# A change to a kernel

A Trainium2 kernel in raw Bass. Each change is traced through the code before it is run; then its result is given, and at the end why.

## The inputs

From the reference program:

~~~python
D_MODEL = 2048
BATCH = 1
SEQ = 256
DEPTH = 1
N_META = 16
BLOCK_Q = 128
ROPE_THETA = 500000.0
EPS = 1e-6
N_DIFF_HEADS = 8
DIFF_HEAD_DIM = 64
DIFF_V_DIM = 2 * DIFF_HEAD_DIM
DIFF_ROT_DIM = DIFF_HEAD_DIM // 4
N_FOX_HEADS = 8
FOX_HEAD_DIM = 128
N_BRANCH = 2
DIFF_QK_W = N_DIFF_HEADS * 2 * DIFF_HEAD_DIM
DIFF_V_W = N_DIFF_HEADS * DIFF_V_DIM
FOX_W = N_FOX_HEADS * FOX_HEAD_DIM
W_IN_SPLITS = (DIFF_QK_W, DIFF_QK_W, DIFF_V_W, FOX_W, FOX_W, FOX_W, N_FOX_HEADS, D_MODEL, D_MODEL)
W_IN_COLS = sum(W_IN_SPLITS)
PEER_HEADS = 8
PEER_N_KEYS = 128
PEER_N_EXPERTS = PEER_N_KEYS * PEER_N_KEYS
PEER_KEY_DIM = 128
PEER_HALF = PEER_KEY_DIM // 2
PEER_TOPK = 16
PEER_CHUNK = 128
kernel_name = 'hybrid_diff_fox_peer_meta'
_drawn_inputs = setup_inputs
def setup_inputs(seed: int = 0) -> dict:
    key = jax.random.key(seed)
    ks = jax.random.split(key, 24)
    f32 = jnp.float32
    nrm = lambda k, shape, sc: jax.random.normal(k, shape, f32) * sc
    L_ = DEPTH
    return {
        'x': nrm(ks[0], (BATCH, SEQ, D_MODEL), 1.0),
        'meta_tokens': nrm(ks[1], (N_META, D_MODEL), 1.0),
        'norm_mix_g': 1.0 + nrm(ks[2], (L_, D_MODEL), 0.02),
        'w_in': nrm(ks[3], (L_, D_MODEL, W_IN_COLS), D_MODEL ** -0.5),
        'b_forget': 2.0 + nrm(ks[4], (L_, N_FOX_HEADS), 0.5),
        'b_gate': nrm(ks[5], (L_, N_BRANCH, D_MODEL), 0.02),
        'diff_q_norm_g': 1.0 + nrm(ks[6], (L_, DIFF_HEAD_DIM), 0.02),
        'diff_k_norm_g': 1.0 + nrm(ks[7], (L_, DIFF_HEAD_DIM), 0.02),
        'fox_q_norm_g': 1.0 + nrm(ks[8], (L_, FOX_HEAD_DIM), 0.02),
        'fox_k_norm_g': 1.0 + nrm(ks[9], (L_, FOX_HEAD_DIM), 0.02),
        'lambda_q1': nrm(ks[10], (L_, DIFF_HEAD_DIM), 0.1),
        'lambda_k1': nrm(ks[11], (L_, DIFF_HEAD_DIM), 0.1),
        'lambda_q2': nrm(ks[12], (L_, DIFF_HEAD_DIM), 0.1),
        'lambda_k2': nrm(ks[13], (L_, DIFF_HEAD_DIM), 0.1),
        'diff_subln_g': 1.0 + nrm(ks[14], (L_, DIFF_V_DIM), 0.02),
        'w_branch_diff': nrm(ks[15], (L_, DIFF_V_W, D_MODEL), DIFF_V_W ** -0.5),
        'w_branch_fox': nrm(ks[16], (L_, FOX_W, D_MODEL), FOX_W ** -0.5),
        'w_out': nrm(ks[17], (L_, D_MODEL, D_MODEL), D_MODEL ** -0.5),
        'norm_peer_g': 1.0 + nrm(ks[18], (L_, D_MODEL), 0.02),
        'peer_w_query': nrm(ks[19], (L_, D_MODEL, PEER_HEADS * PEER_KEY_DIM), D_MODEL ** -0.5),
        'peer_sub_keys': nrm(ks[20], (L_, PEER_HEADS, 2, PEER_N_KEYS, PEER_HALF), PEER_HALF ** -0.5),
        'peer_expert_u': nrm(ks[21], (L_, PEER_N_EXPERTS, D_MODEL), D_MODEL ** -0.5),
        'peer_expert_v': nrm(ks[22], (L_, PEER_N_EXPERTS, D_MODEL), PEER_HEADS ** -0.5),
    }
def setup_inputs(seed=0):
    import zlib
    import numpy as np
    out = dict(_drawn_inputs(seed))
    spreads = {}
    factors = {'b_gate': 5.61,
     'diff_q_norm_g': 3.004,
     'diff_k_norm_g': 3.153,
     'fox_q_norm_g': 17.527,
     'fox_k_norm_g': 18.597,
     'lambda_q1': 6.328,
     'diff_subln_g': 9.302,
     'norm_peer_g': 11.389}
    for name, (base, spread) in spreads.items():
        noise = np.random.default_rng([zlib.crc32(name.encode()), seed]).standard_normal(out[name].shape)
        drawn = base * np.exp(spread * noise) if base else spread * noise
        out[name] = __import__('jax').numpy.asarray(drawn.astype(out[name].dtype))
    for name, factor in factors.items():
        out[name] = (out[name] * factor).astype(out[name].dtype)
    return out
~~~

## The kernel

This version passes the check below. Parts that the changes do not touch are left out, as marked.

~~~python
import numpy as np
from contextlib import ExitStack
import concourse.bass as bass
from concourse import mybir
F32 = mybir.dt.float32
F32R = mybir.dt.float32r
U32 = mybir.dt.uint32
BF16 = mybir.dt.bfloat16
ACT = mybir.ActivationFunctionType
ALU = mybir.AluOpType
AX = mybir.AxisListType
ds = bass.ds
P = 128
D = 2048
KC = D // P
META = 16
T = 256
L = META + T
HEADS = 8
PER_HEAD = 10
NK = 128
TOPK = 16
NSEL = HEADS * TOPK
TD = 192
# ... lines 25 to 31 stand in the diff
NEG = -1e30
LOWEST = -3.0e38
B_W_IN = HEADS * PER_HEAD
B_BRANCH, B_OUT, B_QUERY, B_U, B_V = KC, KC, HEADS, NK, NK
F_BRANCH = B_W_IN
F_OUT = F_BRANCH + B_BRANCH
F_QUERY = F_OUT + B_OUT
F_U = F_QUERY + B_QUERY
F_V = F_U + B_U
BLOCKS = F_V + B_V
PIECES = [(0, 2), (2, 4), (4, 8), (8, 12), (12, 16)]
# ... lines 43 to 45 left out
KEYS = (META + P, META + 2 * P)
# ... lines 47 to 54 left out
    at, out = 0, {}
# ... lines 56 to 60 left out
    at, width = columns(CONSTS)
# ... lines 62 to 96 left out
def spread(ap, dim, n):
    shape = list(ap.shape)
    shape[dim] = n
    return ap.broadcast_to(shape)
class Chain:
    def __init__(self, eng, sem):
        self.eng, self.sem, self.base, self.n = eng, sem, 0, 0
# ... lines 104 to 114 left out
        self.base, self.n, self.per_turn = self.start + i * per_turn, 0, per_turn
    def leave(self, turns):
        assert self.n == self.per_turn, (self.n, self.per_turn)
        self.base, self.n = self.start + turns * self.per_turn, 0
def hybrid_layer(nc, stream, u_cols, u_rows, v_rows, x_t, params, consts, h1_rows, gates_at, out):
    with ExitStack() as ctx:
        def sb(name, cols, dt=F32):
            return ctx.enter_context(nc.sbuf_tensor(name, [P, cols], dt))
        def sem(name):
            return ctx.enter_context(nc.semaphore(name))
# ... lines 125 to 130 left out
        psum = ctx.enter_context(nc.psum_tensor("psum", [P, 8 * 512], F32))
        def bank(b, a=0, w=512):
            return psum[:, b * 512 + a:b * 512 + a + w]
# ... lines 134 to 136 left out
            def take(self, w):
                a = self.a
                self.a += w
                assert self.a <= self.b, (self.a, self.b)
                return arena[:, a:a + w]
# ... lines 142 to 159 left out
        C = {n: c_sb[:, a:a + w] for n, (a, w) in c_at.items()}
# ... lines 161 to 170 left out
        sums = [small[:, n * L:(n + 1) * L] for n in range(4)]
# ... lines 172 to 191 left out
        h1T = w2.take(KC * T).rearrange("p (k t) -> p k t", k=KC)
        br = [w2.take(T) for _ in range(2)]
        h2 = merged
# ... lines 195 to 198 left out
        qT = w3.take(HEADS * T).rearrange("p (h t) -> p h t", h=HEADS)
        st = Region(NK * TD - 8 * TD - 4 * HEADS * NK, NK * TD - 8 * TD).take(4 * HEADS * NK).rearrange(
# ... lines 201 to 206 left out
        best, index, gate_exp = (late.take(TOPK) for n in range(3))
        ju = late.take(TOPK).bitcast(U32)
        neg_best, gate_sum = late.take(1), late.take(2)
# ... lines 210 to 213 left out
        sparse_row, sparse_gate, dense_at, dense_gate, dots = (keep[:, n * ROWS:(n + 1) * ROWS] for n in range(5))
        sparse, dense = (keep[:, 2 * n * ROWS:2 * (n + 1) * ROWS].rearrange("p (z m) -> p z m", z=2) for n in range(2))
        sc = small[:, 0:2 * NK].rearrange("p (c n) -> p c n", c=2)
        sc_left = small[:, 256:256 + 2 * NK].rearrange("p (c n) -> p c n", c=2)
        cand, cand_left = small[:, 512:768], small[:, 768:1024]
        eq = small[:, 512:1024].rearrange("p (k c m) -> p k c m", k=TOPK, c=2)
        few = small[:, 1024:1024 + TOPK + 6]
        iota16 = few[:, 0:TOPK]
        token = [few[:, TOPK + b:TOPK + b + 1] for b in range(2)]
        coef = [few[:, TOPK + 2 + 2 * b:TOPK + 4 + 2 * b] for b in range(2)]
        few_from = C["iota16"]
# ... lines 225 to 233 stand in the diff
        zeros.take(HEADS * L)
        zeros = zeros.take(P)
        W = arena[:, 0:NK * TD].rearrange("p (c t) -> p c t", c=NK)
        xhi, xlo = (xr[:, n * KC * L:(n + 1) * KC * L].rearrange("p (k t) -> p k t", k=KC) for n in range(2))
        yhi, ylo = (xr[:, n * KC * T:(n + 1) * KC * T].rearrange("p (k t) -> p k t", k=KC) for n in range(2))
        z_all = xr[:, 0:2 * KC * T].rearrange("p (z g k t) -> p z k g t", z=2, g=T // TS, k=KC)
        zhi, zlo = (z_all[:, z] for z in range(2))
        z_sparse = xr[:, 0:2 * KC * T].rearrange("p (z g n) -> p z g n", z=2, g=T // TS)[:, :, TD // TS, :]
        lows = [wlo.rearrange("p (z n) -> p z n", z=2), z_sparse]
        W_AT = (2 * KC * T, 0)
        Whi = [xr[:, a:a + TD] for a in W_AT]
        Wlo = [xr[:, a + TD:a + 2 * TD] for a in W_AT]
# ... lines 246 to 264 stand in the diff
        landed = [sem(f"half_landed{s}") for s in range(4)]
        hi_done, lo_done, half_done = sem("hi_done"), sem("lo_done"), sem("half_multiplied")
        bank_free = sem("bank_free")
        loaded, x_loaded = sem("constants_loaded"), [sem(f"x_loaded{n}") for n in range(4)]
        first_loaded, params_loaded, sums_done = sem("first_constants_loaded"), sem("params_loaded"), sem("sums_done")
        wf_split, wf_rest = sem("forget_weights_hi"), sem("forget_weights_lo")
        sq_done, ms_done, std_done = sem("squares_done"), sem("mean_square_done"), sem("std_done")
        normed, split_hi, split_lo = sem("normed"), sem("x_hi_done"), sem("x_lo_done")
        forget_ps, forget_z, forget_e = sem("forget_logits"), sem("forget_z"), sem("forget_ln")
        forget_abs, cum_done, cum_moved, lam_dots, lam_exp = (
            sem("forget_abs"), sem("cum_done"), sem("cum_moved"), sem("lambda_dots"), sem("lambda_exp"))
        dve_s, act_s = sem("vector_chain"), sem("scalar_chain")
        head_ms, head_std, head_normed = sem("head_mean_square"), sem("head_std"), sem("head_normed")
        rot_done, roped = sem("rope_swapped"), sem("roped")
# ... lines 279 to 293 stand in the diff
        acc_moved, sparse_out, low_sb, res_sb, tail_moved = (
            sem("accumulator_moved"), sem("sparse_rows_summed"), sem("low_rows_in_sbuf"), sem("high_rows_in_sbuf"),
            [sem(f"low_rows_moved{n}") for n in range(2)])
        scattered = [sem(f"gates_scattered{b}") for b in range(2)]
        gates_in, scaled = [sem(f"gates_in{n}") for n in range(2)], sem("weights_gated")
        o_ms, o_std_done, heads_normed = sem("head_out_mean_square"), sem("head_out_std"), sem("head_out_normed")
        w_hi, w_lo = sem("expert_weight_hi"), sem("expert_weight_lo")
        rows_back = [sem(f"h1_rows_back{n}") for n in range(2)]
        out_sb, stored = sem("out_in_sbuf"), sem("stored")
        block = ctx.enter_context(nc.Block())
        def hi_half(act, base, k):
            s = k % 4
            act.wait_ge(landed[s], base * 4 + 16 * (k // 4 + 1))
            nc.scalar.activation(whi[:, s * HALF:(s + 1) * HALF], raw[:, s * HALF:(s + 1) * HALF],
                                 ACT.Copy).then_inc(hi_done, 1)
        def lo_half(dve, base, k):
            s = k % 4
            dve.wait_ge(hi_done, base + k + 1)
            nc.vector.tensor_tensor(wlo[:, k % 2 * HALF:(k % 2 + 1) * HALF], raw[:, s * HALF:(s + 1) * HALF],
                                    f(whi[:, s * HALF:(s + 1) * HALF]), ALU.subtract).then_inc(lo_done, 1)
        def hi_block(act, b):
            act.wait_ge(block_landed[b % 3], 16 * (b // 3 + (b % 3 == 2)))
            nc.scalar.activation(whi[:, b % 2 * D:(b % 2 + 1) * D], slots[b % 3], ACT.Copy).then_inc(hi_done, 2)
        def lo_block(dve, b):
            dve.wait_ge(hi_done, 2 * F_U + 2 * b + 2)
            dve.wait_ge(half_done, 2 * F_U + 2 * b - 2)
# ... lines 320 to 322 left out
        def _(sp):
            for k in range(0, KC, 4):
                sp.dma_start(xT[:, k:k + 4, :].rearrange("p k t -> p (k t)"),
                             x_t[:, k * L:(k + 4) * L]).then_inc(x_loaded[k // 4], 16)
                if k == 0:
                    sp.dma_start(c_sb[:, 0:FIRST_CONSTS], consts[:, 0:FIRST_CONSTS]).then_inc(first_loaded, 16)
# ... lines 329 to 333 left out
            sp.dma_start(p_sb, params).then_inc(params_loaded, 16)
            for s in range(2, 4):
                load(s, s)
            sp.dma_start(c_sb[:, FIRST_CONSTS:], consts[:, FIRST_CONSTS:]).then_inc(loaded, 16)
            with sp.Fori(0, F_U // 2) as i:
                for s in range(4):
                    sp.wait_ge(lo_done, i * 4 + (s + 1))
                    load(i * 4 + (4 + s), s)
            def load_block(b):
                sp.dma_start(slots[b % 3], u_blocks[b] if b < B_U else v_blocks[b - B_U]).then_inc(block_landed[b % 3], 16)
            def load_gates(p):
                sp.dma_start(gate_in[p % 2], gates_at[:, 2 * p:2 * p + 2, :].rearrange("p c t -> p (c t)")
                             ).then_inc(gates_in[p % 2], 16)
            def move_picks(h):
                sp.wait_ge(picked[1], h + 1)
                if h > 1:
                    sp.wait_ge(moved[h % 2], 64 * (h // 2))
                at = slice(h * NS, (h + 1) * NS)
                for dst, side in ((dense, 0), (sparse, 1)):
# ... lines 353 to 359 stand in the diff
                load_block(n + 3)
                for h in range(HEADS):
                    if n == (route_at(2 * h, 7) + 5) // 2:
                        move_picks(h)
                if n == B_U - 6:
                    sp.wait_ge(scattered[0], 16 * NSEL)
                    sp.wait_ge(scattered[1], 16 * ROWS)
                    for p in range(2):
                        load_gates(p)
                c = n - B_U
                if c % 2 == 0 and 0 <= c < B_V - 4:
                    sp.wait_ge(scaled, c + 2)
                    load_gates(c // 2 + 2)
            sp.wait_ge(lo_done, 2 * BLOCKS - 4)
            sp.dma_start(h1_low, h1_rows[:, 0:D]).then_inc(rows_back[0], 16)
            sp.wait_ge(lo_done, 2 * BLOCKS - 2)
            sp.dma_start(h1_high, h1_rows[:, D:2 * D]).then_inc(rows_back[1], 16)
            sp.wait_ge(row_used, 2 * ROWS)
            sp.dma_start(res[TS:P, :], acc[0:TS, :]).then_inc(acc_moved, 16)
            for n in range(4):
                sp.wait_ge(out_sb, n + 1)
                sp.dma_start(out[0:P, n * 512:(n + 1) * 512], arena[:, n * 512:(n + 1) * 512]).then_inc(stored, 16)
            sp.wait_ge(sparse_out, 2)
            sp.dma_start(out[TD:T, :], res[TS:P, :]).then_inc(stored, 16)
            for n in range(2):
                sp.wait_ge(out_sb, 5 + n)
                sp.dma_start(out[P:TD, n * HALF:(n + 1) * HALF],
                             res[0:TS, n * HALF:(n + 1) * HALF]).then_inc(stored, 16)
            sp.wait_ge(stored, 16 * 7)
            sp.wait_ge(rows_out, 16)
        @block.tensor
        def _(pe):
            mm = nc.tensor.matmul
# ... lines 393 to 407 left out
            def mul_block(base, k, b_free, acc, hi, lo, split=None):
                pe.wait_ge(bank_free, b_free)
                first, second = {}, {}
                if split is not None:
                    first, second = ({a - c: split + n + 1 for n, (a, b) in enumerate(PIECES) if c <= a < c + 8}
                                     for c in (0, 8))
                mul_half(base, k, acc, hi[0:8], lo[0:8], True, False, first)
                mul_half(base, k + 1, acc, hi[8:16], lo[8:16], False, True, second)
# ... lines 416 to 431 left out
            with pe.Fori(0, HEADS) as i:
# ... lines 433 to 438 left out
                for p in range(PER_HEAD):
                    wide = p in (1, 3, 4, 5)
                    hi, lo = kv if wide else qg
# ... lines 442 to 462 left out
                    if p == 6:
                        pe.wait_ge(head_normed, i * 2 + 2)
                        pe.wait_ge(cum_fixed, i + 1)
                        for n, keys in enumerate(KEYS):
                            acc = bank(4, n * KEYS[0], keys)
# ... lines 468 to 473 left out
                        nc.tensor.transpose(psum[0:META, b * 512:b * 512 + P], vT[j][:, 0:META], C["ident"])
# ... lines 475 to 486 left out
                            nc.tensor.transpose(bank(b, T + n * P, P), src[:, a + META:a + META + P], C["ident"])
# ... lines 488 to 503 left out
            hi, lo = [yhi[:, k, :] for k in range(KC)], [ylo[:, k, :] for k in range(KC)]
            def branch_block(i, q, split):
                pe.wait_ge(bank_free, i * 2 + (F_BRANCH + q + 1))
                base = i * 4 + 2 * F_BRANCH
# ... lines 508 to 521 left out
            with pe.Fori(0, B_OUT // 2 - 1) as i:
                for q in range(2, 4):
                    mul_block(i * 4 + 2 * F_OUT, 2 * q, i * 2 + (F_OUT + q + 1), bank(q - 2, 0, T), hi, lo)
                    h1_square(i * 2 + (q - 1), i * 2 + (q + 4), False, False)
            h1_square(KC - 1, KC + 4, False, True).then_inc(ms_done, 1)
            def h1_to_rows(b, at, first, end):
                for k in range(first, end):
                    last = nc.tensor.transpose(bank(at, (k - first) * P, P), h1T[:, k, b * P:(b + 1) * P], C["ident"])
                last.then_inc(rows_ps, 1)
            pe.wait_ge(bank_free, 2 + F_QUERY)
            h1_to_rows(1, 0, KC // 2, KC)
            h1_to_rows(0, 2, 0, KC)
            pe.wait_ge(std_done, 2)
# ... lines 535 to 564 stand in the diff
                pe.wait_ge(lo_done, base * 2 + 2 * b + 2)
                for c in range(KC):
                    last = mm(bank(at, 0, TD), low(q, c), zhi[:, c, 0:TD // TS, :], start=False, stop=c == KC - 1)
# ... lines 568 to 573 stand in the diff
            def value_block(base, c, first):
                q = c % 2
                hi_w = whi[:, q * D:(q + 1) * D]
                def part(b, j, at, weights, low_part, begin, end):
                    for n in range(2):
                        src = lows[q][:, j, n * 512:(n + 1) * 512] if low_part else hi_w[:, (2 * j + n) * 512:(2 * j + n + 1) * 512]
                        last = mm(at[:, (b * 4 + j * 2 + n) * 512:(b * 4 + j * 2 + n + 1) * 512], weights, src,
                                  start=begin, stop=end, skip_group_check=True)
# ... lines 582 to 592 stand in the diff
                pe.wait_ge(lo_done, base * 2 + 2 * F_V + 2 * c + 2)
# ... lines 594 to 601 stand in the diff
                for q in range(2):
                    value_block(i * 2, 2 + q, False)
        @block.scalar
        def _(act):
            A = nc.scalar.activation
# ... lines 607 to 611 left out
            hi_half(act, 0, 0)
# ... lines 613 to 615 left out
            A(rstd0, bank(7, 0, L), ACT.Sqrt, bias=eps).then_inc(std_done, 1)
            act.wait_ge(params_loaded, 16)
            A(wf_hi, C["w_forget"], ACT.Copy).then_inc(wf_split, 1)
            hi_half(act, 0, 1)
            act.nop().then_inc(bank_free, 2)
            act.nop().then_inc(o_ready, 1)
            for a, b in PIECES:
                act.wait_ge(normed, b)
                A(xhi[:, a:b, :], hn[:, a:b, :], ACT.Copy).then_inc(split_hi, 1)
# ... lines 625 to 628 left out
            A(z8, psum[0:HEADS, 6 * 512:6 * 512 + L], ACT.Identity, bias=C["b_forget"][0:HEADS, :]).then_inc(forget_z, 1)
            act.wait_ge(lam_dots, 1)
            A(scal[:, 4:6], scal[:, 2:4], ACT.Exp).then_inc(lam_exp, 1)
# ... lines 632 to 634 left out
            with act.Fori(0, HEADS) as i:
                names = ["dq", "dk", "fq", "fk"]
                for p in range(PER_HEAD):
# ... lines 638 to 648 left out
                    else:
                        g = i * 4 + (p - 6)
                        A(gates[:, ds(g, 1), :].rearrange("p a t -> p (a t)"), bank(p % 2, 0, T), ACT.Identity,
                          bias=C["b_gate"][:, ds(g, 1)]).then_inc(bank_free, 1)
# ... lines 653 to 658 left out
                    if p == 3:
                        act.wait_ge(cum_moved, 32 * HEADS)
                        first, second, minus = (C["rows01"][0:2, n:n + 1] for n in range(3))
                        A(cum_q[0:2, :], cum_rows[0:2, ds(i * L + META, T)], ACT.Identity, scale=first, bias=second)
                        A(cum_k[0:2, :], cum_rows[0:2, ds(i * L, L)], ACT.Identity, scale=minus,
                          bias=first).then_inc(cum_fixed, 1)
                    if p in (2, 4):
# ... lines 666 to 670 left out
                        A(qk_std[:, at:at + n], bank(3 if p == 2 else 4, 0, L), ACT.Sqrt,
                          bias=eps).then_inc(head_std, 1)
                    if p in (5, 6):
# ... lines 674 to 677 left out
                        for c in ((0, 1), (2,))[j]:
                            act.wait_ge(masked, i * 3 + c + 1)
                            for n, keys in enumerate(KEYS):
                                s = prob[c][:, n * KEYS[0]:n * KEYS[0] + keys]
                                last = A(s, s, ACT.Exp, scale=-1.0, bias=neg_max[:, 2 * c + n:2 * c + n + 1],
                                         accum_out=zsum[:, 2 * c + n:2 * c + n + 1])
# ... lines 684 to 697 left out
            def sigmoids(i, q):
# ... lines 699 to 714 left out
            for a, b in PIECES:
                if a == HEADS:
                    act.wait_ge(half_done, 2 * F_OUT)
                act.wait_ge(bank_free, 2 + F_BRANCH + b)
                A(yhi[:, a:b, :], merged[:, a:b, :], ACT.Copy).then_inc(split_hi, 1)
            branch_hi(last, 3)
            with act.Fori(0, B_OUT // 2) as i:
                for q in range(2):
                    for j in range(2):
                        act.wait_ge(half_done, i * 4 + (2 * F_OUT + 2 * q + j + 1))
                        if j:
                            act.wait_ge(bank_free, i * 2 + (F_OUT + q + 3))
                            A(h2_sq[:, ds(i * 2 + q, 1), :], h1T[:, ds(i * 2 + q, 1), :], ACT.Square
                              ).then_inc(sq_done, 1)
                        hi_half(act, i * 4 + 2 * F_OUT, 2 * q + 4 + j)
            A(scal[:, 8:9], C["one"][:, 0:1], ACT.Sqrt)
            act.wait_ge(ms_done, 2)
            A(rstd2, bank(7, 0, T), ACT.Sqrt, bias=eps).then_inc(std_done, 1)
            act.wait_ge(rows_ps, 1)
            A(rows[:, D + HALF:2 * D], bank(0, 0, HALF), ACT.Copy).then_inc(rows_act, 1)
            for a, b in PIECES:
                act.wait_ge(normed, KC + b)
                A(zhi[:, a:b], h2[:, a:b, :].rearrange("p k (g t) -> p k g t", t=TS), ACT.Copy).then_inc(split_hi, 1)
            act.wait_ge(rows_ps, 3)
            A(rows[:, 0:D], bank(2, 0, D), ACT.Copy)
# ... lines 740 to 787 stand in the diff
                A(one_weight(n), bank(U_BANKS[n % 4], TD, TD), ACT.Copy).then_inc(low_part, 1)
# ... lines 789 to 795 stand in the diff
                act.wait_ge(scaled, chunk + 1)
                A(Whi[q], one_weight(chunk), ACT.Copy)
                A(Wagain[q], one_weight(chunk)[:, P:TD], ACT.Copy).then_inc(w_hi, 1)
            for q in range(2):
                weight_hi(q, q)
            for c in range(B_V - 2):
# ... lines 802 to 808 stand in the diff
            for j in range(2):
                act.wait_ge(half_done, 2 * BLOCKS - 1 + j)
                A(low_rows[TS:P, j * HALF:(j + 1) * HALF], psum[TS:P, 2048 + j * HALF:2048 + (j + 1) * HALF],
                  ACT.Copy).then_inc(low_sb, 1)
                act.wait_ge(low_sb, j + 1)
                act.dma_start(low_rows[0:TS, j * HALF:(j + 1) * HALF],
                              low_rows[TS:P, j * HALF:(j + 1) * HALF]).then_inc(tail_moved[j], 16)
        @block.gpsimd
        def _(pool):
# ... lines 818 to 824 left out
            width = NK * TD // HEADS
            for h in range(HEADS):
                pool.wait_ge(o_ready, 2 * h + 1)
                pool.dma_start(blank[:, h * width:(h + 1) * width].rearrange("p (a n) -> p a n", n=P),
                               spread(zeros.unsqueeze(1), 1, width // P)).then_inc(zeroed, 16)
# ... lines 830 to 838 stand in the diff
                                        ).then_inc(row_in[s], 16)
            def scatter(b, at, gate):
                pool.indirect_dma_start(every, bass.IndirectOffsetOnAxis(at.bitcast(U32), 0), gate, None,
                                        compute_op=ALU.add).then_inc(scattered[b], 16)
            def scatter_first(h, k):
                if k == 0:
                    pool.wait_ge(picked[0], h + 1)
                    if h:
                        pool.wait_ge(scattered[0], 16 * TOPK * h)
                n = h * TOPK + k
                scatter(0, pick_at[:, n:n + 1], pick_gate[:, n:n + 1])
            def scatter_rest(h, k):
                if k == 0:
                    pool.wait_ge(moved[h % 2], 64 * (h // 2 + 1))
                    if h:
                        pool.wait_ge(scattered[1], 16 * NS * h)
# ... lines 855 to 874 stand in the diff
            ch = Chain(dve, dve_s)
            for n in range(4):
                dve.wait_ge(sq_done, n + 1)
                V.tensor_reduce(sums[n], hn[:, 4 * n:4 * n + 4, :].rearrange("p k t -> p t k"), AX.X,
                                ALU.add).then_inc(sums_done, 1)
            lo_half(dve, 0, 0)
            dve.wait_ge(std_done, 1)
            ch.link(V.reciprocal(rstd0, rstd0))
            def x_lo(n):
                a, b = PIECES[n]
                dve.wait_ge(split_hi, n + 1)
                V.tensor_tensor(xlo[:, a:b, :], hn[:, a:b, :], f(xhi[:, a:b, :]), ALU.subtract).then_inc(split_lo, 1)
            dve.wait_ge(params_loaded, 16)
            for n, (a, b) in enumerate(PIECES):
                for k in range(a, b):
                    V.scalar_tensor_tensor(hn[:, k, :], xT[:, k, :], C["g_mix"][:, k:k + 1], rstd0, ALU.mult,
                                           ALU.mult).then_inc(normed, 1)
# ... lines 892 to 920 left out
            V.tensor_tensor_scan(e_, C["one"][0:HEADS, :].broadcast_to([HEADS, L]), z, 0.0, ALU.mult, ALU.add).then_inc(cum_done, 1)
            with dve.Fori(0, HEADS) as i:
# ... lines 923 to 927 left out
                def mask_max(c, b):
                    for n, keys in enumerate(KEYS):
                        a = n * KEYS[0]
                        last = V.tensor_tensor_reduce(out=prob[c][:, a:a + keys], in0=bank(b, a, keys),
                                                      in1=C["mask"][:, a:a + keys], scale=-1.0, scalar=3e38,
                                                      op0=ALU.add, op1=ALU.min,
                                                      accum_out=neg_max[:, 2 * c + n:2 * c + n + 1])
# ... lines 935 to 1033 left out
            for n, (a, b) in enumerate(PIECES):
                if a == HEADS:
                    merge_product(last, 1, 1)
                    merge_sum(last, 1)
                    dve.wait_ge(bank_free, 2 + F_OUT)
                piece_lo(merged[:, a:b, :], n, 10)
            lo_half(dve, last * 4 + 2 * F_BRANCH, 5)
            with dve.Fori(0, B_OUT // 2) as i:
                for q in range(2):
                    for j in range(2):
                        dve.wait_ge(half_done, i * 4 + (2 * F_OUT + 2 * q + j + 1))
                        if j:
                            V.tensor_tensor(h1T[:, ds(i * 2 + q, 1), :].rearrange("p a t -> p (a t)"), bank(q, 0, T),
                                            xT[:, ds(i * 2 + q, 1), META:L].rearrange("p a t -> p (a t)"),
                                            ALU.add).then_inc(bank_free, 1)
                        lo_half(dve, i * 4 + 2 * F_OUT, 2 * q + j + 2)
            def h2_lo(n):
                a, b = PIECES[n]
                dve.wait_ge(split_hi, 15 + n + 1)
                V.tensor_tensor(zlo[:, a:b], h2[:, a:b, :].rearrange("p k (g t) -> p k g t", t=TS), f(zhi[:, a:b]),
                                ALU.subtract).then_inc(split_lo, 1)
            dve.wait_ge(bank_free, 2 + F_QUERY)
            dve.wait_ge(std_done, 2)
            ch.link(V.reciprocal(rstd2, rstd2))
            for n, (a, b) in enumerate(PIECES):
                for k in range(a, b):
                    V.scalar_tensor_tensor(h2[:, k, :], h1T[:, k, :], C["g_peer"][:, k:k + 1], rstd2, ALU.mult,
                                           ALU.mult).then_inc(normed, 1)
                if n:
# ... lines 1063 to 1078 stand in the diff
                if m == 0:
                    dve.wait_ge(sc_ready, t + 1)
                    ch.stand(0)
                    V.max(vals[:, 0, 0:8], sc[:, 0, :])
                    ch.link(V.max(vals[:, 1, 0:8], sc[:, 1, :]), True)
                    V.max_index(idxu[:, 0, 0:8], vals[:, 0, 0:8], sc[:, 0, :])
                if m == 1:
                    V.max_index(idxu[:, 1, 0:8], vals[:, 1, 0:8], sc[:, 1, :])
                    V.match_replace(sc_left[:, 0, :], vals[:, 0, 0:8], sc[:, 0, :], LOWEST)
                    ch.link(V.match_replace(sc_left[:, 1, :], vals[:, 1, 0:8], sc[:, 1, :], LOWEST), True)
# ... lines 1089 to 1092 left out
                if m == 3:
                    V.max_index(idxu[:, 1, 8:16], vals[:, 1, 8:16], sc_left[:, 1, :]).then_inc(sc_taken, 1)
                    dve.wait_ge(sc_taken, t + 2)
# ... lines 1096 to 1104 left out
                if m == 5:
# ... lines 1106 to 1108 left out
                    V.tensor_scalar(jh[:, 0, :], ju, 4, None, ALU.logical_shift_right).then_inc(best_ready, 1)
                    ch.link(V.tensor_scalar(jh[:, 1, :], ju, TOPK - 1, None, ALU.bitwise_and))
                if m == 6:
                    ch.link(V.tensor_copy(jf, jh))
                    ch.link(V.tensor_tensor(eq, spread(jf.rearrange("p c k -> p k c").unsqueeze(3), 3, TOPK),
                                            spread(spread(iota16.unsqueeze(1).unsqueeze(1), 1, TOPK), 2, 2),
                                            ALU.is_equal))
                if m == 7:
                    ch.link(V.tensor_tensor(eq, eq, spread(idxs.unsqueeze(1), 1, TOPK), ALU.mult))
                    ch.link(V.tensor_reduce(index, eq.rearrange("p k c m -> p k (c m)"), AX.X, ALU.add))
                    mine = slice(h * TOPK, (h + 1) * TOPK)
                    at = mixed[h][:, 0, :] if b else pick_at[:, mine]
                    V.tensor_scalar(at.bitcast(U32), index, token[b], None, ALU.add)
                if m == 8:
                    mine = slice(h * TOPK, (h + 1) * TOPK)
                    gate = mixed[h][:, 1, :] if b else pick_gate[:, mine]
                    dve.wait_ge(best_exp, t + 1)
# ... lines 1126 to 1146 stand in the diff
                if m in ROUTE_STEPS:
                    route(*ROUTE_STEPS[m])
                if m in GATE_STEPS:
                    route(GATE_STEPS[m], 8)
                if m in ROW_STEPS:
                    n = ROW_STEPS[m]
                    if n < ROWS:
# ... lines 1154 to 1159 stand in the diff
                V.tensor_tensor(W[:, chunk, :], W[:, chunk, :], gate_in[n][:, q * TD:(q + 1) * TD], ALU.mult).then_inc(scaled, 1)
            def weight_lo(chunk):
                q = chunk % 2
                dve.wait_ge(w_hi, chunk + 1)
                V.tensor_tensor(Wlo[q], W[:, chunk, :], f(Whi[q]), ALU.subtract).then_inc(w_lo, 1)
            def expert_sum(n):
                dve.wait_ge(half_done, 2 * F_U + 2 * n + 2)
                dve.wait_ge(low_part, n + 1)
                V.tensor_tensor(W[:, n, :], bank(U_BANKS[n % 4], 0, TD), W[:, n, :], ALU.add).then_inc(bank_free, 1)
            for n in range(B_U):
# ... lines 1170 to 1190 left out
            V.tensor_tensor(res[TS:P, :], res[TS:P, :], acc[TS:P, :], ALU.add).then_inc(sparse_out, 1)
# ... lines 1192 to 1207 left out
def lay_out(inputs):
# ... lines 1209 to 1219 left out
    first = cols.reshape(KC, P, F_U, P).transpose(2, 1, 0, 3).reshape(F_U, P, D)
# ... lines 1221 to 1224 left out
    for at, part in ((0, first), (F_U, u[0:2])):
# ... lines 1226 to 1229 left out
    at, width = columns(PARAMS)
# ... lines 1231 to 1261 left out
~~~

## The check

Each version is built for the chip and then run in the instruction-level simulator with its race detector on. The run must end, and the outputs must be finite and agree with the reference within bounds. A version can fail by a data race, a semaphore race, a deadlock, NaN or inf, wrong values, a read of memory that it has not written, or a refusal by the build. The simulator fills memory that was never written with NaN and refuses most reads of bytes that still belong to an earlier tile. The race detector takes semaphore waits and drains, with what follows from them, as order. Queue order serves between TensorE's matmuls and transposes, except in the row-tile case below; on another engine it does not order a compute instruction's write after an earlier compute instruction's read, whatever the distance. It also counts as data races, when nothing orders them, two engines on one PSUM bank and 32-partition quadrant, reads included; two matmuls from different row tiles of one tiling mode into one bank and quadrant; and two Pool instructions in which different Q7 cores both read or both write the same 16 partitions, the cores being counted from each operand's start partition. A wait on an engine's compute instruction covers its earlier compute instructions. Most reads of SBUF or PSUM bytes last written under another tensor's name are refused, padding included.

## Change 1, to the kernel above

~~~diff
--- before.py
+++ after.py
@@ -25,7 +25,7 @@
 TS = T - TD
 NS = TOPK // 2
 ROWS = HEADS * NS
-RING = 2
+RING = 3
 EPS = 1e-6
 LAM_INIT = 0.2
 HALF = 1024
@@ -225,9 +225,10 @@
         few_at = c_at["iota16"][0]
         few_from = c_sb[:, few_at:few_at + TOPK + 6]
         top = Region(NK * TD, NK * T)
-        x_rows = top.take(D)
-        acc = x_rows
         got = [top.take(D) for _ in range(RING)]
+        acc = got[2]
+        x_rows = psum[:, 4 * 512:4 * 512 + D]
+        x_twice = h1T[:, 0:KC // 2, :].rearrange("p k t -> p (k t)").rearrange("p (k r t) -> p k r t", r=2, t=TS)
         slots = [raw[:, 0:D], raw[:, D:2 * D], top.take(D)]
         gate_in = [small[:, 2 * n * TD:2 * (n + 1) * TD] for n in range(2)]
         zeros = r_low.again()
@@ -246,19 +247,29 @@
         Wagain = [xr[:, a + 2 * TD:a + 2 * TD + TS] for a in W_AT]
         Wboth = [xr[:, a + TD + P:a + 2 * TD + TS] for a in W_AT]
         u_blocks, v_blocks = (t.rearrange("(c p) n -> c p n", p=P) for t in (u_cols, v_rows))
-        TURN = 13
+        TURN = 14
         ROUTES = 2 * HEADS
+        BEFORE = 12
         def route_at(t, m):
-            return (t * 8 + m) * TURN // 8
-        def row_at(s):
-            return 2 * TURN + 4 + s * (4 * NK - 12 - 2 * TURN - 4) // (2 * ROWS)
+            n = t * 8 + m - BEFORE
+            return n if t < 2 else 4 + (n - 4) * TURN // 8
+        def row_at(n):
+            if n < ROWS:
+                return 12 + n * (2 * B_U - 18) // (ROWS - 1)
+            return 2 * B_U + 8 + (n - ROWS) * (2 * B_V - 20) // ROWS
+        def row_buffer(n):
+            return n % (RING if n < ROWS else 2)
+        def row_loads(n):
+            s = row_buffer(n)
+            return 16 * (n // RING + 1 if n < ROWS else (ROWS + RING - 1 - s) // RING + (n - ROWS) // 2 + 1)
         ROUTE_STEPS = {route_at(t, m): (t, m) for t in range(ROUTES) for m in range(8)}
         GATE_STEPS = {route_at(t, 7) + 3: t for t in range(ROUTES)}
         ROW_STEPS = {row_at(n): n for n in range(2 * ROWS)}
         assert len(ROUTE_STEPS) == 8 * ROUTES and len(ROW_STEPS) == 2 * ROWS
         h1_high, res, low_rows, h1_low = slots[2], got[0], got[1], slots[1]
-        SCORES = ((6, 0), (2, 4))
-        U_BANKS = (2, 3, 5, 7)
+        U_BANKS = (0, 1, 2, 3)
+        def score_bank(h):
+            return 2 + h % 2
         def f(ap):
             return ap.bitcast(F32)
         block_landed = [sem(f"block_landed{s}") for s in range(3)]
@@ -279,15 +290,13 @@
         cum_fixed, scored, masked, exped = sem("cum_rows_fixed"), sem("scored"), sem("masked"), sem("exponentials")
         prob_ready, vt_done, v_ready = sem("probabilities"), sem("v_transposed"), sem("v_ready")
         pt_done, pt_ready, pv_done, o_ready = sem("p_transposed"), sem("p_ready"), sem("pv_done"), sem("heads_out")
-        sig_done, key_scores, scores_sb, scores_dve = (
-            sem("sigmoids"), sem("key_scores"), sem("scores_tile0"), sem("scores_tile1"))
+        sig_done, key_scores, scores_sb = sem("sigmoids"), sem("head_key_scores"), sem("head_scores_in_sbuf")
         rows_ps, rows_act, rows_out = sem("h1_rows_psum"), sem("h1_rows_in_sbuf"), sem("h1_rows_stored")
         sc_ready, sc_taken, best_ready, best_exp = (
             sem("head_scores_ready"), sem("head_scores_taken"), sem("head_best_ready"), sem("head_best_exp"))
         zero_set, zeroed, picked = sem("zeros_set"), sem("gates_zeroed"), [sem(f"picks_ready{b}") for b in range(2)]
         moved = [sem(f"picks_moved{n}") for n in range(2)]
-        x_rows_ps, x_rows_sb, x_rows_twice = (
-            sem("sparse_rows_psum"), sem("sparse_rows_in_sbuf"), sem("sparse_rows_doubled"))
+        x_rows_ps, x_doubled = sem("sparse_rows_psum"), sem("sparse_tokens_doubled")
         row_in, row_used = [sem(f"expert_rows_in{n}") for n in range(RING)], sem("expert_rows_used")
         low_part = sem("x_lo_products")
         dots_act, acc_zero = sem("sparse_gelu"), sem("accumulator_zeroed")
@@ -353,7 +362,7 @@
                     for j in range(2):
                         sp.dma_start(dst[j * TS:(j + 1) * TS, :, at],
                                      mixed[h][side * TS:(side + 1) * TS, :, j * NS:(j + 1) * NS]).then_inc(moved[h % 2], 16)
-            sp.wait_ge(x_rows_sb, 1)
+            sp.wait_ge(x_rows_ps, 1)
             load_block(2)
             for n in range(B_U + B_V - 3):
                 sp.wait_ge(lo_done, 2 * F_U + 2 * n + 2)
@@ -535,30 +544,34 @@
             h1_to_rows(1, 6, 0, KC // 2)
             pe.wait_ge(rows_act, 1)
             hi, lo = [zhi[:, k] for k in range(KC)], [zlo[:, k] for k in range(KC)]
-            for q in range(2):
-                mul_block(2 * F_QUERY, 2 * q, F_QUERY + q + 1, bank(q, 0, T), hi, lo, None if q else 15)
-            pe.wait_ge(rows_act, 2)
-            for k in range(KC):
-                last = nc.tensor.transpose(bank(2, k * P, P), h2[:, k, P:T], C["ident"])
-            last.then_inc(x_rows_ps, 1)
-            with pe.Fori(0, B_QUERY // 2 - 1) as i:
-                for q in range(2, 4):
-                    mul_block(i * 4 + 2 * F_QUERY, 2 * q, i * 2 + (F_QUERY + q + 1), bank(q - 2, 0, T), hi, lo)
-            pe.wait_ge(x_rows_sb, 1)
-            pe.wait_ge(bank_free, 2 + F_U)
-            for b in range(2):
-                for g in range(2 * HEADS):
-                    h, r = g % HEADS, slice(64 * (g // HEADS), 64 * (g // HEADS) + 64)
-                    last = mm(bank((SCORES[b][g // HEADS]), h * NK, NK),
-                              qT[r, h, b * P:(b + 1) * P], C["sub_keys"][r, h * NK:(h + 1) * NK],
-                              start=True, stop=True)
+            def head_scores(h):
+                pe.wait_ge(bank_free, 2 + F_QUERY + h + 1)
+                pe.wait_ge(scores_sb, h - 1) if h > 1 else None
+                for b in range(2):
+                    for c in range(2):
+                        r = slice(64 * c, 64 * c + 64)
+                        last = mm(bank(score_bank(h), (2 * b + c) * NK, NK), qT[r, h, b * P:(b + 1) * P],
+                                  C["sub_keys"][r, h * NK:(h + 1) * NK], start=True, stop=True)
                 last.then_inc(key_scores, 1)
-            pe.wait_ge(scores_dve, 1)
+            for q in range(B_QUERY):
+                mul_block(2 * F_QUERY, 2 * q, F_QUERY + q + 1, bank(q % 2, 0, T), hi, lo, None if q else 15)
+                if q == 1:
+                    pe.wait_ge(rows_act, 2)
+                    pe.wait_ge(x_doubled, 1)
+                if q:
+                    head_scores(q - 1)
+                if q == 1:
+                    for k in range(KC):
+                        last = nc.tensor.transpose(bank(4, k * P, P), x_twice[:, k].rearrange("p r t -> p (r t)"), C["ident"])
+                    last.then_inc(x_rows_ps, 1)
             def low(q, c):
                 return lows[q % 2][:, c // 8, c % 8 * P:(c % 8 + 1) * P]
             def expert_block(base, b, q):
                 hi_w, at = whi[:, q % 2 * D:(q % 2 + 1) * D], U_BANKS[q]
-                pe.wait_ge(bank_free, base + b + 1 - (2 if b > 3 else 0))
+                if b in (2, 3):
+                    pe.wait_ge(scores_sb, HEADS - 3 + b)
+                else:
+                    pe.wait_ge(bank_free, base + b + 1 - (2 if b > 3 else 0))
                 pe.wait_ge(hi_done, base * 2 + 2 * b + 2)
                 for c in range(KC):
                     mm(bank(at, 0, 2 * TD), hi_w[:, c * P:(c + 1) * P], z_all[:, :, c, 0:TD // TS, :], start=c == 0, stop=False)
@@ -568,6 +581,8 @@
                 last.then_inc(half_done, 2)
             for b in range(4):
                 expert_block(F_U, b, b)
+                if b == 0:
+                    head_scores(HEADS - 1)
             with pe.Fori(0, B_U // 4 - 1) as i:
                 for q in range(4):
                     expert_block(i * 4 + F_U, 4 + q, q)
@@ -582,11 +597,15 @@
                     return last
                 pe.wait_ge(w_hi, base + c + 1)
                 pe.wait_ge(hi_done, base * 2 + 2 * F_V + 2 * c + 2)
+                if first:
+                    pe.wait_ge(bank_free, F_V)
                 part(0, 0, psum, Whi[q][:, 0:P], False, first, False)
                 if first:
                     pe.wait_ge(bank_free, 2 + F_V)
                 part(0, 1, psum, Whi[q][:, 0:P], False, first, False)
                 pe.wait_ge(w_lo, base + c + 1)
+                if first:
+                    pe.wait_ge(row_used, ROWS)
                 for j in range(2):
                     part(0, j, psum, Wlo[q][:, 0:P], False, False, False)
                     part(1, j, psum, Wboth[q], False, first, False)
@@ -594,8 +613,6 @@
                 for j in range(2):
                     part(1, j, psum[0:TS, :], Whi[q][:, P:TD], True, False, True)
                     part(0, j, psum, Whi[q][:, 0:P], True, False, True).then_inc(half_done, 1)
-            pe.wait_ge(scores_sb, 1)
-            pe.wait_ge(scores_dve, 2)
             value_block(0, 0, True)
             value_block(0, 1, False)
             with pe.Fori(0, B_V // 2 - 1) as i:
@@ -740,48 +757,50 @@
             A(rows[:, D:D + HALF], bank(6, 0, HALF), ACT.Copy).then_inc(rows_act, 1)
             act.wait_ge(rows_act, 2)
             act.dma_start(h1_rows, rows).then_inc(rows_out, 16)
-            def query(i, q):
-                act.wait_ge(half_done, i * 4 + (2 * F_QUERY + 2 * q + 2))
-                A(qT[:, ds(i * 2 + q, 1), :].rearrange("p a t -> p (a t)"), bank(q, 0, T),
-                  ACT.Copy).then_inc(bank_free, 1)
-            def query_turn(i):
-                for q in range(2):
-                    query(i, q)
-                    for j in range(2):
-                        hi_half(act, i * 4 + 2 * F_QUERY, 2 * q + 4 + j)
-            query_turn(0)
-            act.wait_ge(x_rows_ps, 1)
-            act.wait_ge(rows_out, 16)
-            A(x_rows[TS:P, :], psum[TS:P, 2 * 512:2 * 512 + D], ACT.Copy).then_inc(x_rows_sb, 1)
-            act.wait_ge(x_rows_sb, 1)
-            act.dma_start(x_rows[0:TS, :], x_rows[TS:P, :]).then_inc(x_rows_twice, 16)
-            with act.Fori(1, B_QUERY // 2) as i:
-                query_turn(i)
-            act.wait_ge(key_scores, 1)
-            for c in range(2):
-                last = A(st[:, :, 0, c, :], bank(SCORES[0][c], 0, HEADS * NK).rearrange("p (h n) -> p h n", h=HEADS),
-                         ACT.Copy)
-            last.then_inc(scores_sb, 1)
+            act.wait_ge(normed, 2 * KC)
+            A(x_twice, spread(h2[:, :, TD:T].unsqueeze(2), 2, 2), ACT.Copy).then_inc(x_doubled, 1)
+            def head_scores(h):
+                act.wait_ge(key_scores, h + 1)
+                if h == 0:
+                    act.wait_ge(split_lo, 20)
+                if h == 3:
+                    act.wait_ge(x_rows_ps, 1)
+                A(st[:, h].rearrange("p b c n -> p (b c n)"), bank(score_bank(h), 0, 4 * NK), ACT.Copy).then_inc(scores_sb, 1)
+            def route_scores(t):
+                act.wait_ge(sc_taken, t + 1)
+                A(sc, st[:, t // 2, 1 - t % 2, :, :], ACT.Copy).then_inc(sc_ready, 1)
+            def route_gates(t):
+                act.wait_ge(best_ready, t + 1)
+                A(gate_exp, best, ACT.Exp, bias=neg_best, accum_out=gate_sum[:, 0:1]).then_inc(best_exp, 1)
+            for q in range(B_QUERY):
+                act.wait_ge(half_done, 2 * F_QUERY + 2 * q + 2)
+                A(qT[:, q, :], bank(q % 2, 0, T), ACT.Copy).then_inc(bank_free, 1)
+                for j in range(2):
+                    hi_half(act, 2 * F_QUERY, 2 * q + 4 + j)
+                if q:
+                    head_scores(q - 1)
+                if q == 1:
+                    route_scores(0)
+                if q == 4:
+                    route_scores(1)
+                if q == 5:
+                    route_gates(0)
             def one_weight(chunk):
                 return W[:, ds(chunk, 1), :].rearrange("p a t -> p (a t)")
-            act.wait_ge(scores_sb, 1)
-            act.wait_ge(scores_dve, 2)
             act.wait_ge(zeroed, 16 * HEADS)
             def gelu(n):
                 act.wait_ge(bank_free, F_U + n + 3)
                 A(one_weight(n), one_weight(n), ACT.Gelu)
             def route_helps(n):
-                for t in range(ROUTES):
-                    if n == max(0, route_at(t, 0) // 2 - 2):
-                        act.wait_ge(sc_taken, t + 1)
-                        A(sc, st[:, t // 2, 1 - t % 2, :, :], ACT.Copy).then_inc(sc_ready, 1)
+                for t in range(1, ROUTES):
+                    if t > 1 and n == max(0, route_at(t, 0) // 2 - 2):
+                        route_scores(t)
                     if n == route_at(t, 5) // 2 + 1:
-                        act.wait_ge(best_ready, t + 1)
-                        A(gate_exp, best, ACT.Exp, bias=neg_best, accum_out=gate_sum[:, 0:1]).then_inc(best_exp, 1)
+                        route_gates(t)
             for n in range(B_U):
+                act.wait_ge(half_done, 2 * F_U + 2 * n + 2)
                 if n == 0:
-                    route_helps(0)
-                act.wait_ge(half_done, 2 * F_U + 2 * n + 2)
+                    head_scores(HEADS - 1)
                 if n == B_U - 2:
                     act.wait_ge(scattered[0], 16 * NSEL)
                     act.wait_ge(scattered[1], 16 * ROWS)
@@ -789,7 +808,7 @@
                 hi_block(act, n + 2)
                 if n:
                     gelu(n - 1)
-                    route_helps(n)
+                route_helps(n)
                 if n == B_U - 1:
                     gelu(n)
             def weight_hi(chunk, q):
@@ -802,7 +821,7 @@
                 act.wait_ge(half_done, 2 * F_V + 2 * c + 2)
                 weight_hi(c + 2, c % 2)
                 hi_block(act, B_U + c + 2)
-                if 2 * B_U + 2 * c + 2 > row_at(ROWS - 1) >= 2 * B_U + 2 * c:
+                if c == 0:
                     act.wait_ge(row_used, ROWS)
                     A(dots, dots, ACT.Gelu).then_inc(dots_act, 1)
             act.wait_ge(row_used, 2 * ROWS)
@@ -830,9 +849,9 @@
             pool.wait_ge(zeroed, 16 * HEADS)
             every = gates_at.rearrange("p c t -> (p c t)").unsqueeze(1)
             def gather(n):
-                s = n % RING
+                s = row_buffer(n)
                 if n >= RING:
-                    pool.wait_ge(row_used, n - RING + 1)
+                    pool.wait_ge(row_used, n - (RING if n <= ROWS + 1 else 2) + 1)
                 h, table = n % ROWS, (u_rows, v_rows)[n // ROWS]
                 pool.indirect_dma_start(got[s], None, table,
                                         bass.IndirectOffsetOnAxis(sparse_row[:, h:h + 1].bitcast(U32), 0)
@@ -855,20 +874,17 @@
                 n = h * NS + k
                 scatter(1, dense_at[:, n:n + 1], dense_gate[:, n:n + 1])
             pool.wait_ge(rows_out, 16)
-            for m in range(2 * B_U):
-                for n in range(2 * ROWS):
-                    if m == (row_at(n - RING) + 1 if n >= RING else TURN + 4 * n):
-                        if n < ROWS and n % NS == 0:
-                            pool.wait_ge(moved[n // NS % 2], 64 * (n // NS // 2 + 1))
-                        gather(n)
-                for h in range(HEADS):
-                    if 0 <= m - route_at(2 * h, 7) - 9 < NS:
-                        scatter_rest(h, m - route_at(2 * h, 7) - 9)
-                    if 0 <= m - route_at(2 * h + 1, 7) - 5 < TOPK:
-                        scatter_first(h, m - route_at(2 * h + 1, 7) - 5)
-            for n in range(2 * ROWS):
-                if n >= RING and row_at(n - RING) + 1 >= 2 * B_U:
-                    gather(n)
+            for h in range(HEADS):
+                pool.wait_ge(moved[h % 2], 64 * (h // 2 + 1))
+                for k in range(NS):
+                    gather(h * NS + k)
+                    for n in range(3 * k, 3 * k + 3):
+                        if n < NS:
+                            scatter_rest(h, n)
+                        else:
+                            scatter_first(h, n - NS)
+            for n in range(ROWS, 2 * ROWS):
+                gather(n)
         @block.vector
         def _(dve):
             V = nc.vector
@@ -1063,16 +1079,6 @@
                     h2_lo(n - 1)
             h2_lo(len(PIECES) - 1)
             V.tensor_copy(few, few_from)
-            with dve.Fori(0, B_QUERY // 2) as i:
-                for q in range(2):
-                    for j in range(2):
-                        dve.wait_ge(half_done, i * 4 + (2 * F_QUERY + 2 * q + j + 1))
-                        lo_half(dve, i * 4 + 2 * F_QUERY, 2 * q + j + 2)
-            dve.nop().then_inc(sc_taken, 1)
-            dve.wait_ge(key_scores, 2)
-            for c in range(2):
-                V.tensor_copy(st[:, :, 1, c, :], bank(SCORES[1][c], 0, HEADS * NK).rearrange("p (h n) -> p h n", h=HEADS)
-                              ).then_inc(scores_dve, 1)
             ch.spare = small[:, 1046:1078]
             def route(t, m):
                 h, b = t // 2, 1 - t % 2
@@ -1126,21 +1132,21 @@
                     ch.link(V.reciprocal(gate_sum[:, 1:2], gate_sum[:, 0:1]))
                     V.tensor_scalar(gate, gate_exp, gate_sum[:, 1:2], None, ALU.mult).then_inc(picked[b], 1)
             def row_product(n):
-                s = n % RING
+                s = row_buffer(n)
                 if n == 0:
-                    dve.wait_ge(x_rows_twice, 16)
-                dve.wait_ge(row_in[s], 16 * (n // RING + 1))
-                V.tensor_tensor_reduce(out=got[s], in0=got[s], in1=x_rows, scale=1.0, scalar=0.0, op0=ALU.mult,
+                    dve.wait_ge(x_rows_ps, 1)
+                dve.wait_ge(row_in[s], row_loads(n))
+                V.tensor_tensor_reduce(out=got[s], in0=x_rows, in1=got[s], scale=1.0, scalar=0.0, op0=ALU.mult,
                                        op1=ALU.add, accum_out=dots[:, n:n + 1]).then_inc(row_used, 1)
             def row_sum(n):
-                s, k = n % RING, n - ROWS
+                s, k = row_buffer(n), n - ROWS
                 if k == 0:
                     dve.wait_ge(row_used, ROWS)
                     V.memset(acc, 0.0).then_inc(acc_zero, 1)
                     dve.wait_ge(acc_zero, 1)
                     dve.wait_ge(dots_act, 1)
                     ch.link(V.tensor_tensor(dots, dots, sparse_gate, ALU.mult))
-                dve.wait_ge(row_in[s], 16 * (n // RING + 1))
+                dve.wait_ge(row_in[s], row_loads(n))
                 dve.wait_ge(row_used, n)
                 V.scalar_tensor_tensor(acc, got[s], dots[:, k:k + 1], acc, ALU.mult, ALU.add).then_inc(row_used, 1)
             def step(m):
@@ -1154,6 +1160,11 @@
                         row_product(n)
                     else:
                         row_sum(n)
+            dve.nop().then_inc(sc_taken, 1)
+            for k in range(2 * B_QUERY):
+                dve.wait_ge(half_done, 2 * F_QUERY + k + 1)
+                lo_half(dve, 2 * F_QUERY, k + 2)
+                step(k - 2 * B_QUERY)
             def gate_weights(chunk):
                 n, q = chunk // 2 % 2, chunk % 2
                 dve.wait_ge(gates_in[n], 16 * (chunk // 4 + 1))
~~~

### Trace

**Step 1. Hunks in order.**
- `RING = 3`: gather ring depth.
- `top` region: `x_rows` leaves SBUF for PSUM banks 4-7. `got` has three buffers, `acc = got[2]`, and `x_twice` is laid over `h1T` chunks 0-7.
- Schedule: `TURN = 14`, `BEFORE`, `route_at`, `row_at`, `row_buffer`, `row_loads`. `U_BANKS = (0, 1, 2, 3)`, and `score_bank(h)` replaces `SCORES`.
- Semaphores: `scores_dve`, `x_rows_sb` and `x_rows_twice` go, `x_doubled` comes.
- SP: the first `load_block(2)` waits on `x_rows_ps`.
- PE: per-head `head_scores` inside an unrolled query loop, transposes of `x_twice` into bank 4 onward, new waits for expert blocks 2 and 3, and `head_scores(7)` after block 0.
- `value_block`: waits on `bank_free` F_V and on `row_used` ROWS.
- ACT: doubles the tokens, copies scores per head, and moves `route_scores` and `route_gates` earlier.
- Pool: `gather` uses `row_buffer` with a new wait, and the order is rewritten.
- DVE: routing starts in the query loop, `row_product` reads PSUM, and waits use `row_loads`.

**Step 2. Space and assertions.** `Region(NK * TD, NK * T)` holds 128*64 = 8192 columns. The old takes were 4*2048, and the new ones are 3*2048 for `got` plus 2048 for `slots[2]`, again 8192. For t < 2, `route_at` gives -12..3. From t = 2 it starts at 4 with stride 1.75, so all 128 keys differ. `row_at` gives 12..250 for products and 264..496 for sums, with strides above 3. Neither assertion fires.

**Step 3. Query pipeline: can the early routing block it?** `step(k - 16)` meets `route(0, 0)` at k = 4, which needs `sc_ready` 1. ACT gives it at q = 1, after `key_scores` 1. PE issues that after block 1, whose low halves 2 and 3 were made at k = 0 and 1. `route(0, 5)` falls at k = 9. ACT asks for `best_ready` 1 at q = 5, after block 5, and its low half 11 is made at k = 9 before the step. `route(1, 0)` at k = 12 needs `sc_ready` 2, which ACT gives at q = 4 once `route(0, 3)` at k = 7 has raised `sc_taken` to 2. No cycle shows here.

**Step 4. Token rows in PSUM.** ACT writes `x_twice` after `normed` 2*KC and after its wait on `rows_ps` 3, so the norm and the row transposes have read `h1T`. PE waits for `x_doubled` 1 and `rows_act` 2 before transposing into banks 4-7. The second `rows_act` increment follows the ACT reads of banks 2-7. DVE reads all four banks with one PSUM input and one SBUF input, which is legal: the Trainium skill's PSUM page allows at most one tensor input from PSUM. Expert blocks stay in banks 0-3. `part(1, ...)` first writes banks 4-7 after `pe.wait_ge(row_used, ROWS)`. This move is ordered.

**Step 5. Head scores: which bank receives which row tile?** The old code had `SCORES = ((6, 0), (2, 4))` indexed by `g // HEADS`. Partitions 0-63 went to banks 6-7 or 2-3, and partitions 64-127 to banks 0-1 or 4-5. The new lines are:

`r = slice(64 * c, 64 * c + 64)`
`mm(bank(score_bank(h), (2 * b + c) * NK, NK), qT[r, h, ...], ...)`

For h = 0:
- b = 0, c = 0: operands at partitions 0-63, output bank 2 columns 0-127.
- b = 0, c = 1: operands at partitions 64-127, output bank 2 columns 128-255.
- b = 1 repeats both at columns 256-383 and 384-511, in the same bank.

Each output has M = 128, so it covers all four quadrants. These are two 64-row tiles of one tiling mode, writing one bank and quadrant. Could a wait lie between them? The only waits are `bank_free` and `scores_sb`, both ahead of the loops, and `key_scores` is raised once after the last matmul. Queue order does not serve across row tiles. The PSUM page says such pairs may not access one bank together, and reports collisions or silently wrong sums. Disjoint columns do not help, because the rule goes by bank and quadrant. Head 0 already has the conflict, and every later head repeats it in bank 2 or 3.

**Step 6. Other bank handovers.** Head h waits for `scores_sb` h-1, which covers the copy of head h-2 in its bank. Expert block 2 waits for 7 (head 6, bank 2), and block 3 for 8 (head 7, bank 3). Blocks 0 and 1 wait for `bank_free` F_U+1 and F_U+2, the copies of query blocks 6 and 7. Value block 0 waits for F_V before banks 0-1, which covers expert sums 0..125, and for F_V+2 before banks 2-3. These close.

**Step 7. Gather ring at the change of table.** Products use n % 3 and sums use n % 2. Load counts by n = 63 are 22, 21 and 21 for the three buffers, and `row_loads` gives the same. Who held `got[0]` before gather 64? `row_buffer(64) = 0`, and `row_buffer(63) = 63 % 3 = 0`, so row 63 did. Gather 64 waits with `RING`, since 64 <= `ROWS + 1`: 64 - 3 + 1 = 62. That covers products 0..61 only, while the reader of `got[0]` is product 63, which raises `row_used` to 64. Gather 63 itself waits for only 61. Both DMAs can therefore be in flight into the same buffer, and gather 64 can overwrite row 63 before DVE multiplies it. The DMA page says DMAs through one engine or queue are not ordered. This is a second data race. The wait for `row_in[0]` at 352 can also be met partly by gather 64's increments.

Gather 65 uses buffer 1, last held by row 61, and its wait of 63 suffices. Gather 66 waits for 65, which covers sum 64. `acc = got[2]` was last used by row 62, and `dve.wait_ge(row_used, ROWS)` stands before the memset. Only gather 64 is wrong.

**Step 8. Remaining places.** The offsets of `st` against `h1T` and `h2` rest on omitted lines. ACT waits for `split_lo` 20 and `x_rows_ps` at heads 0 and 3, but the lines that would show these suffice are left out.

**Step 9. Weighing.** The build assertions shown hold, and the printed waits of the query phase form no cycle. The first fault met is the pair of matmuls of head 0 from row tiles 0 and 64 into bank 2, unordered on every schedule. The reuse of `got[0]` by gather 64 is another race, much later, with a semaphore race beside it. The forecast is a data race reported at the head scores.

Verdict before the run: it fails with a data race (chance of passing: 3 in 100).

### Result

The version failed with a data race.

~~~text
PsumBankConflict: PSUM bank conflict (core 0): PE WRITE(psum) and the earlier PE WRITE(psum) both use PSUM bank 2, partitions 0-31, and nothing orders them: the earlier instruction is PE instruction #5869 and engine PE is only synchronized with PE instructions through #5820. PSUM collision: two Tensor Engine matmuls from different row tiles (stationary operands at SBUF partitions 0 and 64, tiling mode 64x128) write the same PSUM bank quadrant (partitions 0-127 and 0-127) without ordering. The PE array runs different row tiles of one tiling mode concurrently; on trn2 this is NRT error 1004 (PSUM_COLLISION) at 4 or more fp32 columns per matmul and silently wrong sums at 1-2 columns.
Prior Instruction I-2205 :  PE Matmult wait:S[bank_free]>=115 out=[dt.float32@psum_set+1024:[[4096, 128], [1, 128]]] in=[dt.float32@arena_set+12998:[[32768, 64], [1, 128]], dt.float32@arena_set+8704:[[32768, 64], [1, 128]]] start_tensor_calc=True stop_tensor_calc=True tile_size=(64, 128) tile_position=(0, 0) 
Current Instruction I-2206 :  PE Matmult out=[dt.float32@psum_set+1152:[[4096, 128], [1, 128]]] in=[dt.float32@arena_set+2110150:[[32768, 64], [1, 128]], dt.float32@arena_set+2105856:[[32768, 64], [1, 128]]] start_tensor_calc=True stop_tensor_calc=True tile_size=(64, 128) tile_position=(64, 0) 
~~~

## Trying a fix

Step 5 found it: #5869 writes head 0's c = 1 scores into bank 2 from row tile 64, while PE is synchronized only through #5820. A wait between the tiles suffices. Step 7's gather 64 is mended too, and `route_scores` regains its lost `scores_sb` wait.

~~~diff
--- before.py
+++ after.py
@@ -548,10 +548,12 @@
                 pe.wait_ge(bank_free, 2 + F_QUERY + h + 1)
                 pe.wait_ge(scores_sb, h - 1) if h > 1 else None
-                for b in range(2):
-                    for c in range(2):
+                for c in range(2):
+                    if c:
+                        pe.wait_ge(key_scores, 2 * h + 1)
+                    for b in range(2):
                         r = slice(64 * c, 64 * c + 64)
                         last = mm(bank(score_bank(h), (2 * b + c) * NK, NK), qT[r, h, b * P:(b + 1) * P],
                                   C["sub_keys"][r, h * NK:(h + 1) * NK], start=True, stop=True)
-                last.then_inc(key_scores, 1)
+                    last.then_inc(key_scores, 1)
             for q in range(B_QUERY):
                 mul_block(2 * F_QUERY, 2 * q, F_QUERY + q + 1, bank(q % 2, 0, T), hi, lo, None if q else 15)
@@ -761,5 +763,5 @@
             A(x_twice, spread(h2[:, :, TD:T].unsqueeze(2), 2, 2), ACT.Copy).then_inc(x_doubled, 1)
             def head_scores(h):
-                act.wait_ge(key_scores, h + 1)
+                act.wait_ge(key_scores, 2 * h + 2)
                 if h == 0:
                     act.wait_ge(split_lo, 20)
@@ -769,4 +771,5 @@
             def route_scores(t):
                 act.wait_ge(sc_taken, t + 1)
+                act.wait_ge(scores_sb, t // 2 + 1)
                 A(sc, st[:, t // 2, 1 - t % 2, :, :], ACT.Copy).then_inc(sc_ready, 1)
             def route_gates(t):
@@ -852,5 +855,5 @@
                 s = row_buffer(n)
                 if n >= RING:
-                    pool.wait_ge(row_used, n - (RING if n <= ROWS + 1 else 2) + 1)
+                    pool.wait_ge(row_used, n if n == ROWS else n - (RING if n < ROWS else 2) + 1)
                 h, table = n % ROWS, (u_rows, v_rows)[n // ROWS]
                 pool.indirect_dma_start(got[s], None, table,
~~~

Each head now raises `key_scores` twice; PE waits for 2h+1 between row tiles, and ACT copies after 2h+2. The copy still guards the bank before head h+2. Gather 64 waits for 64 products, gather 65 for the same, gather 66 for 65; none closes a cycle. ACT's added wait follows its own copy. The main risk is overlap among left-out regions, since routing now starts during the queries and SP no longer inherits `rows_out`. Chance of passing: 70 in 100.

The patched version passed the check.

The run confirms the patched version as a whole, though not on a chip. The gather and `scores_sb` hunks had no run alone. In the cause, "#5869 writes head 0's c = 1 scores" is false: the message calls #5869 the earlier instruction, so it is the c = 0 write. The patch cures the fault but gives up overlap between a head's row tiles. Gather 65 now waits for 64, though 62 would free its buffer; gather 64 stands before it on Pool with the same wait, so this orders nothing more.

## Why change 1 failed

The check's stated rule decides: queue order serves between TensorE's matmuls and transposes except across row tiles of one tiling mode, and the conflict goes by bank and quadrant, so disjoint columns do not help.

The earlier kernel was protected by `SCORES = ((6, 0), (2, 4))`, which gave each half of each token tile its own pair of banks.

A chip would be harmed too: by the message and the PSUM page, error 1004 at four or more fp32 columns, and these matmuls have 128.

The trace in hindsight. The forecast before the first run was right, and Step 5 decided it.

Step 7's second race recounts correctly, though no run showed it: gather 64 waited for 62 while product 63 still needed `got[0]`. The patched version makes gather 64 wait for 64.

One likely race was missed: `route_scores(0)` reads `st` right after ACT's own `head_scores(0)` wrote it, and `sc_taken` 1, raised by DVE's `nop`, does not cover that write. The patched version adds `act.wait_ge(scores_sb, t // 2 + 1)`; no run tested it alone.

Step 8 rests on left-out lines. The patched version's pass shows no fault there.

To carry over. When matmul outputs are repacked into fewer PSUM banks, list each matmul's operand start partition beside its bank and quadrants, since matmuls from different row tiles of one tiling mode that write one bank and quadrant need a wait or an explicit drain between them, even at disjoint columns.
